# A change to a kernel

A Trainium2 kernel in raw Bass. Each change is traced through the code before it is run; then its result is given, and at the end why.

## The inputs

From the reference program:

~~~python
D_MODEL = 2048
BATCH = 1
SEQ = 256
DEPTH = 1
CHUNK = 64
D_MIX = D_MODEL
HEAD_DIM = 128
LRU_HEADS = 6
D_LRU = LRU_HEADS * HEAD_DIM
CONV_A = 4
LRU_C = 8.0
CONV_GROUPS = 4
D_CONV = CONV_GROUPS * HEAD_DIM
CONV_B = 3
SB_HEADS = 6
D_SB = SB_HEADS * HEAD_DIM
Q_BLOCK = 128
IN_SPLIT_SIZES = (D_LRU, D_LRU, D_CONV, D_CONV, D_CONV, D_SB, D_SB, D_SB)
D_IN = 2 * D_LRU + 3 * D_CONV + 3 * D_SB
N_GROUPS = 4
EXPERTS_PER_GROUP = 8
N_EXPERTS = N_GROUPS * EXPERTS_PER_GROUP
TOP_K = 2
D_EXPERT = 512
ROW_BLOCK = 128
EPS = 1e-6
kernel_name = 'hymba_style_rglru_shortconv_stickbreak_hiermoe'
_drawn_inputs = setup_inputs
def setup_inputs(seed: int = 0) -> dict:
    key = jax.random.key(seed)
    ks = jax.random.split(key, 24)
    f32 = jnp.float32
    nrm = lambda k, shape, sc: jax.random.normal(k, shape, f32) * sc
    u = jax.random.uniform(ks[9], (DEPTH, D_LRU), f32, minval=0.9, maxval=0.999)
    sig = u ** (1.0 / LRU_C)
    lam = jnp.log(sig) - jnp.log1p(-sig)
    return {
        'x': jax.random.normal(ks[0], (BATCH, SEQ, D_MODEL), f32),
        'norm_mix': 1.0 + nrm(ks[1], (DEPTH, D_MODEL), 0.1),
        'w_in': nrm(ks[2], (DEPTH, D_MODEL, D_IN), D_MODEL ** -0.5),
        'conv_a_w': nrm(ks[3], (DEPTH, CONV_A, D_LRU), CONV_A ** -0.5),
        'conv_a_b': nrm(ks[4], (DEPTH, D_LRU), 0.02),
        'lru_wa': nrm(ks[5], (DEPTH, LRU_HEADS, HEAD_DIM, HEAD_DIM), HEAD_DIM ** -0.5),
        'lru_ba': nrm(ks[6], (DEPTH, D_LRU), 0.02),
        'lru_wx': nrm(ks[7], (DEPTH, LRU_HEADS, HEAD_DIM, HEAD_DIM), HEAD_DIM ** -0.5),
        'lru_bx': nrm(ks[8], (DEPTH, D_LRU), 0.02),
        'lru_lam': lam,
        'conv_b_w': nrm(ks[10], (DEPTH, CONV_B, D_CONV), CONV_B ** -0.5),
        'q_norm': 1.0 + nrm(ks[11], (DEPTH, HEAD_DIM), 0.1),
        'k_norm': 1.0 + nrm(ks[12], (DEPTH, HEAD_DIM), 0.1),
        'mix_norm': 1.0 + nrm(ks[13], (DEPTH, D_MIX), 0.1),
        'w_out': nrm(ks[14], (DEPTH, D_MIX, D_MODEL), D_MIX ** -0.5),
        'norm_ffn': 1.0 + nrm(ks[15], (DEPTH, D_MODEL), 0.1),
        'w_router_group': nrm(ks[16], (DEPTH, D_MODEL, N_GROUPS), D_MODEL ** -0.5),
        'b_router_group': nrm(ks[17], (DEPTH, N_GROUPS), 0.01),
        'w_router_expert': nrm(ks[18], (DEPTH, D_MODEL, N_EXPERTS), D_MODEL ** -0.5),
        'b_router_expert': nrm(ks[19], (DEPTH, N_EXPERTS), 0.01),
        'w_gate': nrm(ks[20], (DEPTH, N_EXPERTS, D_MODEL, D_EXPERT), D_MODEL ** -0.5),
        'w_up': nrm(ks[21], (DEPTH, N_EXPERTS, D_MODEL, D_EXPERT), D_MODEL ** -0.5),
        'w_down': nrm(ks[22], (DEPTH, N_EXPERTS, D_EXPERT, D_MODEL), D_EXPERT ** -0.5),
    }
def setup_inputs(seed=0):
    import zlib
    import numpy as np
    out = dict(_drawn_inputs(seed))
    spreads = {}
    factors = {'lru_ba': 8.0, 'lru_bx': 8.0, 'b_router_group': 8.0, 'b_router_expert': 4.225}
    for name, (base, spread) in spreads.items():
        noise = np.random.default_rng([zlib.crc32(name.encode()), seed]).standard_normal(out[name].shape)
        drawn = base * np.exp(spread * noise) if base else spread * noise
        out[name] = __import__('jax').numpy.asarray(drawn.astype(out[name].dtype))
    for name, factor in factors.items():
        out[name] = (out[name] * factor).astype(out[name].dtype)
    return out
~~~

## The kernel

This version passes the check below. Parts that the changes do not touch are left out, as marked.

~~~python
from contextlib import ExitStack
import numpy as np
import concourse.bass as bass
from concourse import mybir
F32 = mybir.dt.float32
F32R = mybir.dt.float32r
BF16 = mybir.dt.bfloat16
I32 = mybir.dt.int32
ALU = mybir.AluOpType
ACT = mybir.ActivationFunctionType
AX = mybir.AxisListType.X
P = 128
# ... lines 13 to 15 left out
def hymba_layer(nc, x, norm_mix, w_in, conv_a_w, conv_a_b, lru_wa, lru_ba, lru_wx, lru_bx, lru_lam,
                conv_b_w, q_norm, k_norm, mix_norm, w_out, norm_ffn, w_router_group, b_router_group,
                w_router_expert, b_router_expert, w_gate, w_up, w_down, out):
    _, SEQ, D = x.shape
    TILES = SEQ // P
    KC = D // P
# ... lines 22 to 26 left out
    NE = w_router_expert.shape[2]
    EG = NE // NG
    F = w_gate.shape[3]
    FC = F // P
    assert (TILES, KC, FC, HA, HB, HC) == (2, 16, 4, 6, 4, 6)
    PW = 256
    PIECE = KC * PW * 4
    MIX_RING, MOE_RING = 4, 8
# ... lines 35 to 42 left out
    N_IN = len(order)
# ... lines 44 to 46 left out
    Y_ORDER = (3, 0, 1, 2)
    PARTS = 6
    SLOTS = 32
    QI = 4
    QUADS = NE // QI
# ... lines 52 to 55 left out
    DB = D // 4
    x_t = x[0].rearrange("(t p) d -> t p d", p=P)
    out_t = out[0].rearrange("(t p) d -> t p d", p=P)
# ... lines 59 to 62 left out
    w_down_p = w_down[0].rearrange("e (p c) n -> e p c n", c=FC)
    with ExitStack() as ctx:
        def sem(name):
            return ctx.enter_context(nc.semaphore(name))
        base = 16512
        def at(name, shape, dt, offset):
            return nc.alloc_sbuf_tensor_at(name, [P] + shape, dt, offset=base + offset)
        o_proj = 6 * PIECE + TILES * D * 4 + 2 * KC * SEQ * 4
# ... lines 71 to 73 left out
        ring = [at(f"ring{i}", [KC * PW], F32, ring_at[i]) for i in range(MOE_RING)]
        twin = [at(f"twin{j}", [2 * KC * PW], F32, ring_at[i]) for j, i in enumerate((6, 1, 3, 4))]
        o = 6 * PIECE
        x_acc = at("x_acc", [TILES, D], F32, o)
        conv_a = at("conv_a", [HA, SEQ], F32, o)
        lru_u = at("lru_u", [HA, SEQ], F32, o + HA * SEQ * 4)
        o += TILES * D * 4
# ... lines 81 to 84 left out
        x_exp = at("x_exp", [KC, QI * SLOTS], F32, o)
# ... lines 86 to 88 left out
        silu_sb = at("silu_sb", [FC, SLOTS], F32, o + 4096)
        hidT = at("hidT", [FC, SLOTS], F32, o + 4608)
        pick = at("pick", [TILES, QI, SLOTS], F32, o + 5120)
        pick_gate = at("pick_gate", [TILES, QI, SLOTS], F32, o + 6144)
# ... lines 93 to 96 left out
        y_item1 = at("y_item1", [DB], F32, o)
        give1 = at("give1", [TILES, P], F32, o + 2048)
        o += KC * SEQ * 4
        h_tok = at("h_tok", [TILES, D], F32, o)
        squares_x = at("squares_x", [TILES, D], F32, o + TILES * D * 4)
# ... lines 102 to 117 left out
        chosen = at("chosen", [TILES, QI, SLOTS], F32, o + 6 * SEQ * 4 + 5 * SEQ * 4)
        assert 2 * (NX + QI) * NE <= 5 * SEQ
        o += 12 * SEQ * 4
        ident = at("ident", [P], F32, o)
# ... lines 122 to 129 left out
        before = at("before", [P], BF16, o)
        ones_b = at("ones_b", [P], BF16, o + 256)
        fold = at("fold", [SLOTS], F32, o + 512)
        iota_s = at("iota_s", [SLOTS], F32, o + 640)
# ... lines 134 to 146 left out
        y_item0 = at("y_item0", [DB], F32, o + 2688)
# ... lines 148 to 151 left out
        y_item, give = [y_item0, y_item1], [give0, give1]
# ... lines 153 to 170 left out
        banks = ctx.enter_context(nc.psum_tensor("banks", [P, 8, 512], F32))
        bank = [banks[:, i, :] for i in range(8)]
        AUX = 4
        HEAD_ACT = (D // 2, D // 2 + D // 8)
# ... lines 175 to 180 stand in the diff
        starter_in = sem("starter_in")
        consts_ready = sem("consts_ready")
        hi_ready, lo_ready = sem("hi_ready"), sem("lo_ready")
        quarter_used = sem("quarter_used")
# ... lines 185 to 214 left out
        table_ready = sem("table_ready")
        piece_used = sem("piece_used")
        gate_folded, fold_full, further_done = sem("gate_folded"), sem("fold_full"), sem("further_done")
        gate_out, up_out = sem("gate_out"), sem("up_out")
# ... lines 219 to 224 stand in the diff
        MOE_ORDER = [6, 7] + [(N_MIX + i) % MIX_RING for i in range(MIX_RING)] + [4, 5]
        MIX_USES = [len(range(i, N_MIX, MIX_RING)) for i in range(MIX_RING)] + [0] * 4
        PER_QUAD = PARTS * QI
        assert PER_QUAD % MOE_RING == 0
# ... lines 229 to 231 left out
        def place_of(k, i):
            return MOE_ORDER[slot_of(PARTS * k + i)]
# ... lines 234 to 249 left out
        def apart(q, k, part):
            return closing_quad(q) and k == QI - 1 and part >= 1
        def first_piece(k, part, h):
            return PARTS * k + ((part + 2 * h) if part < 2 else 4 + h)
        def half_of(q, k, part, h):
            if first_quad(q):
                m = first_piece(k, part, h)
                return starter[:, :] if begun(m) else ring[MOE_ORDER[slot_of(m)]][:, :]
            if apart(q, k, part):
                return ring[half_place(q, k, part, h)][:, :]
            return twin[twin_of(k, part)][:, h * KC * PW:(h + 1) * KC * PW]
        def half_order(q):
            return [(0, 0), (1, 0), (0, 1), (1, 1)] if first_quad(q) else [(0, 0), (0, 1), (1, 0), (1, 1)]
        def piece_source(i, e):
# ... lines 264 to 269 stand in the diff
            return isinstance(q, int) and q == 1
        def closing_quad(q):
            return isinstance(q, int) and q == QUADS - 1
        U_PRM = 0
        U_QK = 1
# ... lines 275 to 277 left out
        U_PV = U_WT + HC
# ... lines 279 to 298 left out
        def _(sp):
            for t in range(TILES):
                sp.dma_start(x_acc[:, t, :], x_t[t]).then_inc(x_in[t], 16)
            sp.dma_start(gain_rows[0:KC, :], norm_mix[0].rearrange("(c p) -> c p", p=P)).then_inc(gain_in, 16)
            def parameters():
                sp.wait_ge(consts_ready, 1)
                for r, src in prm_sources:
                    sp.dma_start(prm_rows[r:r + src.shape[0], :], src).then_inc(par_in, 16)
            def router_parameters():
                sp.dma_start(w_rt[:, :, 0:NG], w_router_group[0].rearrange("(c p) g -> p c g", p=P)).then_inc(router_in, 16)
                sp.dma_start(w_rt[:, :, NG:], w_router_expert[0].rearrange("(c p) g -> p c g", p=P)).then_inc(router_in, 16)
                sp.dma_start(b_rt[:, 0:NG], b_router_group.to_broadcast([P, NG])).then_inc(router_in, 16)
                sp.dma_start(b_rt[:, NG:], b_router_expert.to_broadcast([P, NE])).then_inc(router_in, 16)
                sp.dma_start(gain_ffn[:, :], norm_ffn[0].rearrange("(p c) -> p c", c=KC)).then_inc(router_in, 16)
                sp.wait_ge(hT_full, KC // 2)
                sp.dma_start(lru_w[:, 0], lru_wa[0].rearrange("h i j -> i h j")).then_inc(lru_in, 16)
                sp.dma_start(lru_w[:, 1], lru_wx[0].rearrange("h i j -> i h j")).then_inc(lru_in, 16)
            for n in range(N_MIX):
                if n >= MIX_RING:
                    sp.wait_ge(lo_ready, 4 * (n - MIX_RING) + 4)
                dst = ring[n % MIX_RING][:, :].rearrange("p (c n) -> p c n", c=KC)
                if n < N_IN:
                    src = w_in_p[:, :, order[n] * P:order[n] * P + PW]
                else:
                    src = w_out_p[:, :, (n - N_IN) * PW:(n - N_IN + 1) * PW]
                if n == 0:
                    for k in range(4):
                        sp.dma_start(dst[:, 4 * k:4 * k + 4, :], src[:, 4 * k:4 * k + 4, :]).then_inc(
                            head_w[k] if k < 3 else piece_in[0], 16)
                else:
                    sp.dma_start(dst, src).then_inc(piece_in[n % MIX_RING], 16)
# ... lines 330 to 333 left out
                if n == N_IN + 1:
                    sp.wait_ge(lru_out, 1)
                    for t in range(TILES):
                        sp.dma_start(x_acc[:, t, :], x_t[t]).then_inc(x_again, 16)
            def quad(q, n_extra=None):
                def item_pieces(k, e):
                    for i in range(PARTS):
                        m = PARTS * k + i
                        if m < 2:
                            sp.wait_ge(y_split, 4)
                        elif m < 6:
                            sp.wait_ge(lo_ready, 4 * (N_MIX - 6 + m) + 4)
                        elif m == 6:
                            sp.wait_ge(quarter_used, 4 * N_MIX - 2)
                        elif m <= STARTER:
                            sp.wait_ge(quarter_used, 4 * N_MIX)
                        else:
                            sp.wait_ge(piece_used, m - STARTER if m <= STARTER + MOE_RING else m - MOE_RING + 1)
                        src = piece_source(i, e)
                        dst = starter if begun(m) else ring[place_of(k, i)]
                        sp.dma_start(dst[:, :].rearrange("p (c n) -> p c n", n=src.shape[2]),
                                     src).then_inc(starter_in if begun(m) else piece_in[place_of(k, i)], 16)
                def item_twins(k, e):
                    for part, whole in enumerate((w_gate_p, w_up_p, w_down_p)):
                        j = twin_of(k, part)
                        width = F if part < 2 else D
                        if second_quad(q) and 3 * k + part < 4:
                            sp.wait_ge(piece_used, max(slot_user(2 * j), slot_user(2 * j + 1)) + 1)
                        else:
                            sp.wait_ge(piece_used, q * PER_QUAD + 2 * (3 * k + part) - 6)
# ... lines 364 to 372 stand in the diff
                for k in range(QI):
                    if first_quad(q):
                        item_pieces(k, q * QI + k)
                    elif n_extra is None:
                        item_twins(k, q * QI + k)
                    else:
                        with sp.If(n_extra > (q - QUADS) * QI + k):
                            item_twins(k, sp.value_load(tab[0:1, bass.ds((q - QUADS) * QI + (k + 2), 1)],
# ... lines 381 to 383 left out
            with sp.Fori(2, QUADS - 1) as q:
                quad(q)
            quad(QUADS - 1)
            sp.wait_ge(table_ready, 1)
            n_extra = sp.value_load(tab[0:1, 0:1], min_val=0, max_val=NX - 1)
            with sp.If(n_extra > 0):
                with sp.Fori(QUADS, QUADS + XQ) as q:
# ... lines 391 to 401 stand in the diff
            def ordered(ins):
                steps[0] += 1
                ins.then_inc(pool_step, 1)
                pool.wait_ge(pool_step, steps[0])
            pool.memset(ident[:, :], 0.0)
# ... lines 407 to 414 left out
            pool.iota(iota_s[:, :], [[1, SLOTS]], base=1, channel_multiplier=0,
# ... lines 416 to 422 left out
            pool.affine_select(out=ident[:, :], in_=ident[:, :], compare_op=ALU.not_equal, fill=1.0,
# ... lines 424 to 426 left out
            for j in range(P // SLOTS):
# ... lines 428 to 430 left out
                pool.affine_select(out=fold[:, :], in_=fold[:, :], compare_op=ALU.not_equal, fill=1.0,
                                   base=-SLOTS * j, pattern=[[-1, SLOTS]], channel_multiplier=1)
                if j + 1 < P // SLOTS:
# ... lines 434 to 437 left out
            for t in range(TILES):
                pool.wait_ge(rstd1_ready, t + 1)
                for k in range(2, 4):
                    d = slice(k * D // 4, (k + 1) * D // 4)
                    pool.tensor_scalar(h_tok[:, t, d], x_acc[:, t, d], ssq[:, t, 2:3], None,
                                       ALU.mult).then_inc(h_late, 1)
            def square_blocks(dst, src, ready):
                pool.tensor_tensor(dst, src, src, ALU.mult).then_inc(ready, 1)
# ... lines 446 to 478 left out
            for k in range(N_OUT):
                pool.wait_ge(proj_free, N_IN + k + 1)
                rows = slice(k * PW // KC, (k + 1) * PW // KC)
                for t in range(TILES):
                    ins = pool.tensor_copy(x2_perm[:, t, :, rows].rearrange("p c k -> p k c"),
                                           x_acc[:, t, k * PW:(k + 1) * PW].rearrange("p (k c) -> p k c", c=KC))
                ins.then_inc(x2_perm_ready, 1)
        @block.scalar
        def _(act):
# ... lines 488 to 498 left out
            for t in range(TILES):
                act.wait_ge(x_in[t], 16)
                act.activation(squares_x[:, t, 0:HEAD_ACT[t]], x_acc[:, t, 0:HEAD_ACT[t]], ACT.Square,
                               accum_out=ssq[:, t, 4:5]).then_inc(ssq_ready, 1)
                act.wait_ge((head_sum, var_ready)[t], 1)
                act.activation(ssq[:, t, 2:3], ssq[:, t, 0:1], ACT.Sqrt, scale=1.0 / D,
                               bias=c_eps[:, 0:1]).then_inc((head_std, std_ready)[t], 1)
            act.wait_ge(rstd1_ready, 1)
            for k in range(2):
                d = slice(k * D // 4, (k + 1) * D // 4)
                act.activation(h_tok[:, 0, d], x_acc[:, 0, d], ACT.Copy, scale=ssq[:, 0, 2:3]).then_inc(h0_ready, 1)
            act.wait_ge(gain_full, 1)
            act.activation(gain_mix[:, :], bank[6][:, 0:KC], ACT.Copy).then_inc(gain_ready, 1)
# ... lines 512 to 520 left out
            def parameters():
                act.wait_ge(aux_full, U_PRM + 1)
                act.activation(prm[:, 0:R_ALL], aux(U_PRM)[:, 0:R_ALL], ACT.Copy).then_inc(aux_free, 1)
# ... lines 524 to 526 left out
            def split_high(n, quarters=range(4)):
                if 0 in quarters and n > 0:
                    act.wait_ge(piece_in[n % MIX_RING], 16 * (n // MIX_RING + 1))
                for k in quarters:
                    g = 4 * n + k
                    if n == 0:
                        act.wait_ge(head_w[k] if k < 3 else piece_in[0], 16)
# ... lines 534 to 536 left out
                    src = ring[n % MIX_RING][:, kk * 4 * PW:(kk + 1) * 4 * PW].rearrange("p (c n) -> p c n", c=4)
                    act.activation(w_hi[:, k], src, ACT.Copy).then_inc(hi_ready, 1)
            def empty_projection(n):
                act.wait_ge(quarter_used, 4 * n + 4)
                act.activation(proj_place(n), cross_part(n), ACT.Copy).then_inc(cross_out, 1)
            def stick_scores(b):
                z = scores[b][:, 0]
                act.wait_ge(aux_full, U_Z + 2 * b + 1)
                act.activation(z[:, :, P:3 * P], aux(U_Z + 2 * b)[:, :].rearrange("p (h k) -> p h k", h=2),
                               ACT.Copy, scale=float(P) ** -0.5).then_inc(aux_free, 1)
                act.wait_ge(aux_full, U_Z + 2 * b + 2)
                act.activation(z[:, :, 0:P], aux(U_Z + 2 * b + 1)[:, 0:2 * P].rearrange("p (h k) -> p h k", h=2),
                               ACT.Copy, scale=float(P) ** -0.5).then_inc(aux_free, 1)
# ... lines 550 to 563 left out
            def weights_transposed(h):
                act.wait_ge(aux_full, U_WT + h + 1)
                act.activation(scores[h // 2][:, 1, h % 2, :], aux(U_WT + h)[:, 0:3 * P], ACT.Copy).then_inc(aux_free, 1)
            def attention_out(b):
                act.wait_ge(aux_full, U_PV + b + 1)
                act.activation(proj[:, BLK_Q + 2 * b:BLK_Q + 2 * b + 2, :],
                               aux(U_PV + b)[:, :].rearrange("p (h k) -> p h k", h=2), ACT.Copy).then_inc(aux_free, 1)
# ... lines 571 to 700 left out
            def item_step(q, k):
                i = q * QI + k
                begins = first_quad(q) and k == 0
                act.wait_ge(piece_used, i * PARTS + half_order(q).index((0, 1)) + 1)
                if not begins:
                    act.wait_ge(fold_full, i)
                act.activation(gate_sb[:, :].rearrange("p (f k) -> p f k", f=FC),
                               b_gate[:, :].rearrange("p (k f) -> p f k", f=FC), ACT.Copy).then_inc(gate_out, 1)
# ... lines 709 to 711 left out
                act.activation(silu_sb[:, :, :], b_fold[:, 0:P].rearrange("p (f s) -> p f s", f=FC),
                               ACT.Silu).then_inc(silu_ready, 1)
                act.wait_ge(give_full, i + 1)
                if not (first_quad(q) and k < 2):
# ... lines 716 to 723 stand in the diff
                        item_step(q, k)
                    else:
                        with act.If(n_extra > (q - QUADS) * QI + k):
                            item_step(q, k)
            quad(0)
# ... lines 729 to 734 stand in the diff
                with act.Fori(QUADS, QUADS + XQ) as q:
                    with act.If(n_extra > (q - QUADS) * QI):
                        quad(q, n_extra)
        @block.vector
        def _(dve):
# ... lines 740 to 744 left out
            def token_rstd(round_):
# ... lines 746 to 750 left out
                ordered(dve.tensor_scalar(w, w, -0.5, 1.5, ALU.mult, ALU.add))
                ordered(dve.tensor_tensor(r, r, w, ALU.mult))
            for t in range(TILES):
# ... lines 754 to 756 left out
                ordered(dve.scalar_tensor_tensor(squares_x[:, t, HEAD_ACT[t]:], x_acc[:, t, HEAD_ACT[t]:], 1.0,
                                                 x_acc[:, t, HEAD_ACT[t]:], ALU.mult, ALU.mult, accum_out=part[:, 1:2]))
                dve.wait_ge(ssq_ready, t + 1)
                dve.tensor_tensor(total, part[:, 0:1], part[:, 1:2], ALU.add).then_inc((head_sum, var_ready)[t], 1)
                dve.wait_ge((head_sum, var_ready)[t], 1)
                ordered(dve.tensor_scalar(var, total, 1.0 / D, EPS, ALU.mult, ALU.add))
# ... lines 763 to 766 left out
                dve.scalar_tensor_tensor(r, w, 1.5, r, ALU.add, ALU.mult).then_inc(rstd1_ready, 1)
                dve.wait_ge(rstd1_ready, t + 1)
            for k in range(2):
                d = slice(k * D // 4, (k + 1) * D // 4)
                dve.tensor_scalar(h_tok[:, 1, d], x_acc[:, 1, d], ssq[:, 1, 2:3], None, ALU.mult).then_inc(h1_ready, 1)
# ... lines 772 to 781 left out
            def softplus_lam():
                dve.wait_ge(lam_exp, 1)
                e_, s_, s2 = lru_t[:, 1, :], lru_t[:, 0, :], lru_t[:, 2, :]
                ordered(dve.tensor_scalar(s_, e_, 2.0, None, ALU.add))
# ... lines 786 to 789 left out
                for k in range(8, 0, -1):
                    ordered(dve.scalar_tensor_tensor(lru_c[:, :], lru_c[:, :], 1.0 / (2 * k + 1), s2, ALU.add, ALU.mult))
                ordered(dve.scalar_tensor_tensor(lru_c[:, :], lru_c[:, :], 1.0, s_, ALU.add, ALU.mult))
                ordered(dve.tensor_scalar(s2, prm[:, R_LAM:R_LAM + HA], -1.0, 0.0, ALU.mult, ALU.max))
                ordered(dve.scalar_tensor_tensor(lru_c[:, :], lru_c[:, :], 2.0, s2, ALU.mult, ALU.add))
                ordered(dve.tensor_scalar(lru_c[:, :], lru_c[:, :], 2 * LRU_C, None, ALU.mult))
            def split_low(n, quarters=range(4)):
                for k in quarters:
# ... lines 798 to 802 left out
                    src = ring[n % MIX_RING][:, kk * 4 * PW:(kk + 1) * 4 * PW].rearrange("p (c n) -> p c n", c=4)
                    dve.tensor_tensor(w_lo[:, k], src, w_hi[:, k].bitcast(F32), ALU.subtract).then_inc(lo_ready, 1)
            def add_projection(n):
                dve.wait_ge(cross_out, n + 1)
                dve.tensor_tensor(proj_place(n), proj_place(n), main_part(n), ALU.add).then_inc(proj_free, 1)
# ... lines 808 to 816 left out
            def causal_conv(dst, src, taps, tap_col, bias_col, heads, dst0, src0):
                for h in heads:
                    d, s = dst[:, dst0 + h, :], src[:, src0 + h, :]
# ... lines 820 to 822 left out
                    else:
                        ins = dve.tensor_scalar(d, s, prm[:, last:last + 1],
                                                prm[:, bias_col + h:bias_col + h + 1], ALU.mult, ALU.add)
                for back in range(1, taps):
                    ordered(ins)
                    for h in heads:
                        d, s = dst[:, dst0 + h, :], src[:, src0 + h, :]
                        w = tap_col(taps - 1 - back, h)
                        ins = dve.scalar_tensor_tensor(d[:, back:], s[:, 0:SEQ - back], prm[:, w:w + 1],
                                                       d[:, back:], ALU.mult, ALU.add)
# ... lines 833 to 856 left out
            def y_split_low(k):
                dve.wait_ge(y_hi_ready, k + 1)
                for _, a, b in Y_RUNS[Y_ORDER[k]]:
                    place = slice(a + 4 * (k - Y_ORDER[k]), b + 4 * (k - Y_ORDER[k]))
# ... lines 861 to 868 left out
            def residual(k):
# ... lines 870 to 872 left out
                dst = x_acc[:, :, k * PW:(k + 1) * PW]
                ordered(dve.tensor_tensor(dst, dst, main_part(N_IN + k), ALU.add))
                dve.tensor_tensor(dst, dst, cross_part(N_IN + k), ALU.add).then_inc(proj_free, 1)
            y_, w_ = proj[:, BLK_XA:BLK_XA + HA, :], conv_a[:, :, :]
            for n in range(N_MIX):
# ... lines 878 to 911 left out
                if n == 15:
# ... lines 913 to 915 left out
                    dve.scalar_tensor_tensor(w_, w_, 1.0, y_, ALU.add, ALU.mult).then_inc(expm1_ready, 1)
# ... lines 917 to 942 left out
            dve.tensor_scalar(ssq[:, :, 1:2], ssq[:, :, 0:1], 1.0 / D, EPS, ALU.mult, ALU.add).then_inc(var_ready, 1)
# ... lines 944 to 1001 left out
            ordered(dve.tensor_tensor(t8, one1, one2, ALU.add))
# ... lines 1003 to 1006 left out
            dve.tensor_reduce(pg, g_exp, AX, ALU.add)
            ordered(dve.tensor_scalar(weight1, e_exp, 1.0, None, ALU.add))
# ... lines 1009 to 1013 left out
            ordered(dve.scalar_tensor_tensor(ranks, bank[5][:, 0:TT * NE].rearrange("p (t e) -> p t e", t=TT), 1.0,
                                             sel.rearrange("p t g j -> p t (g j)"), ALU.add, ALU.mult))
            def choose(q, mark):
                r = rank_item[:, :, bass.ds(q * QI, QI)]
                for t in range(TILES):
                    ins = dve.tensor_tensor(chosen[:, t], r[:, t].unsqueeze(2).to_broadcast([P, QI, SLOTS]),
                                            iota_s[:, :].unsqueeze(1).to_broadcast([P, QI, SLOTS]), ALU.is_equal)
# ... lines 1021 to 1025 left out
            def choose_gates(q):
                g = gate_item[:, :, bass.ds(q * QI, QI)]
                for t in range(TILES):
                    ins = dve.tensor_tensor(pick_gate[:, t], chosen[:, t],
                                            g[:, t].unsqueeze(2).to_broadcast([P, QI, SLOTS]), ALU.mult)
# ... lines 1031 to 1036 left out
            ordered(dve.tensor_tensor(one1, one1, one2, ALU.add))
# ... lines 1038 to 1046 left out
            def count_further_items():
                ordered(dve.tensor_scalar(incl, cnt, float(SLOTS), None, ALU.is_gt))
                for k in range(2, SEQ // SLOTS):
                    ordered(dve.scalar_tensor_tensor(incl, cnt, float(SLOTS * k), incl, ALU.is_gt, ALU.add))
                ordered(dve.tensor_copy(excl, incl))
                ordered(dve.tensor_tensor_scan(incl, excl, excl, 0.0, ALU.add, ALU.max))
# ... lines 1053 to 1056 left out
            def fill_table():
                ordered(dve.tensor_tensor(cr, mt, by_expert(iota_e[:, 0:NE]), ALU.mult))
                dve.tensor_reduce(ntab[:, 2:2 + M], cr, AX, ALU.add)
                ordered(dve.tensor_copy(ntab[:, 0:1], incl[:, NE - 1:NE]))
                ordered(dve.tensor_scalar(ntab[:, 1:2], ntab[:, 0:1], 0.0, float(QUADS - 1), ALU.is_gt, ALU.add))
                for k in range(1, XQ):
                    ordered(dve.scalar_tensor_tensor(ntab[:, 1:2], ntab[:, 0:1], float(QI * k), ntab[:, 1:2],
                                                     ALU.is_gt, ALU.add))
                dve.tensor_copy(tab[:, :], ntab[:, 0:2 + NX]).then_inc(table_ready, 1)
            def rank_further_items(t):
                ordered(dve.tensor_tensor(cr, by_item, by_expert(excl), ALU.subtract))
                ordered(dve.tensor_scalar(cr, cr, -float(SLOTS), -float(SLOTS), ALU.mult, ALU.add))
                ordered(dve.tensor_tensor(cr, cr, by_expert(rank_item[:, t, 0:NE]), ALU.add))
                ordered(dve.tensor_tensor(cr, cr, mt, ALU.mult))
                ordered(dve.tensor_reduce(rank_item[:, t, NE:NE + M], cr, AX, ALU.add))
                ordered(dve.tensor_tensor(cr, mt, by_expert(gate_item[:, t, 0:NE]), ALU.mult))
                ordered(dve.tensor_reduce(gate_item[:, t, NE:NE + M], cr, AX, ALU.add))
            further = [count_further_items, fill_table, lambda: rank_further_items(0), lambda: rank_further_items(1)]
            def gather_out(q):
                for b in range(4):
                    dve.wait_ge(gath_full, q * 4 + (b + 1))
                    if not first_quad(q) and b == 0:
                        dve.wait_ge(piece_used, q * PER_QUAD - 2)
# ... lines 1080 to 1083 left out
            def accumulate(i, t):
                for n in range(4):
                    dve.wait_ge(comb_full, i * 8 + (4 * t + n + 1))
                    dst = x_acc[:, t, n * DB:(n + 1) * DB]
                    dve.tensor_tensor(dst, dst, b_comb[n][:, :], ALU.add).then_inc(acc_done, 1)
            def item_step(q, k, further_quad=False):
                i = q * QI + k
                begins = first_quad(q) and k == 0
                if not begins and not further_quad:
                    accumulate(i - 1, 0)
                    accumulate(i - 1, 1)
                dve.wait_ge(piece_used, i * PARTS + 4)
                if not begins:
                    dve.wait_ge(fold_full, i)
                dve.tensor_copy(up_sb[:, :].rearrange("p (f k) -> p f k", f=FC),
                                b_up[:, :].rearrange("p (k f) -> p f k", f=FC)).then_inc(up_out, 1)
                dve.wait_ge(silu_ready, i + 1)
                if not begins:
                    dve.wait_ge(piece_used, i * PARTS)
                dve.wait_ge(fold_full, i + 1)
# ... lines 1104 to 1114 stand in the diff
                    choose(q, q + 1)
                    choose_gates(q)
                gather_out(q)
                if n_extra is None and not closing_quad(q):
                    choose(q + 1, q + 2)
                for k in range(QI):
# ... lines 1121 to 1124 left out
                    else:
                        with dve.If(n_extra > (q - QUADS) * QI + k):
                            item_step(q, k, True)
                if n_extra is None and not closing_quad(q):
                    dve.wait_ge(give_full, (q + 1) * QI)
                    choose_gates(q + 1)
            quad(0)
# ... lines 1132 to 1141 stand in the diff
                dve.tensor_copy(hidT[:, 0, 0:1], silu_sb[:, 0, 0:1]).then_inc(further_done, 1)
        @block.tensor
        def _(pe):
            def keep_clock(scratch, n):
                for _ in range(n):
                    pe.matmul(scratch[:, 0:P], ident[:, :], ident[:, :], start=True, stop=True)
            pe.wait_ge(consts_ready, 2)
            keep_clock(bank[7], 14)
            pe.wait_ge(gain_in, 16)
            pe.transpose(bank[6][:, 0:KC], gain_rows[0:KC, :], ident[0:KC, 0:KC]).then_inc(gain_full, 1)
            def transpose_h(t, k):
# ... lines 1153 to 1156 left out
                for j in (2 * k, 2 * k + 1):
                    for c in range(2):
                        ins = pe.transpose(bank[j][:, c * SEQ + t * P:c * SEQ + (t + 1) * P],
                                           h_tok[:, t, (2 * j + c) * P:(2 * j + c + 1) * P], ident[:, :])
                    if t == 1:
                        ins.then_inc(hT_full, 1)
            for k in range(2):
                transpose_h(0, k)
                keep_clock(bank[7], 2)
# ... lines 1166 to 1168 left out
            def piece(n, parity, kind):
                if not (isinstance(n, int) and n < 2):
                    pe.wait_ge(proj_free, n - 1)
                for k in range(4):
# ... lines 1173 to 1184 left out
                    for cc in range(4):
                        c = 4 * k + cc
                        for b in range(2):
                            dst = bank[2 * parity + b]
                            cols = slice(b * P, (b + 1) * P)
                            w_c, a_c = w_split[:, k, cc], (y_parts if kind == "y" else hT)[:, c]
                            stationary, moving = (w_c, a_c) if kind == "w" else (a_c, w_c)
                            pe.matmul(dst[:, 0:2 * PW], stationary[:, 0, cols], moving.rearrange("p s n -> p (s n)"),
                                      start=(k == 0 and cc == 0), stop=False)
                            ins = pe.matmul(dst[:, PW:2 * PW], stationary[:, 1, cols], moving[:, 0, :],
# ... lines 1195 to 1213 left out
            pe.transpose(aux(U_PRM)[:, 0:P], prm_rows[:, :], ident[:, :]).then_inc(aux_full, 1)
# ... lines 1215 to 1254 left out
            for h in range(HC):
                w = scores[h // 2][:, 0, h % 2, :]
                pe.wait_ge(w_ready, h // 2 + 1)
                for k in range(3):
                    ins = pe.transpose(use(U_WT + h)[:, k * P:(k + 1) * P], w[:, k * P:(k + 1) * P], ident[:, :])
                ins.then_inc(aux_full, 1)
            piece(16, 0, "w")
            for b in range(HC // 2):
                for hh in range(2):
# ... lines 1264 to 1266 left out
                    dst = use(U_PV + b)
                    pe.matmul(dst[:, hh * SEQ:(hh + 1) * SEQ], v_tok[:, 0, h * P:(h + 1) * P], wT[:, 0:SEQ],
                              start=True, stop=False)
                    ins = pe.matmul(dst[:, hh * SEQ + P:(hh + 1) * SEQ], v_tok[:, 1, h * P:(h + 1) * P],
# ... lines 1271 to 1282 left out
            def transpose_x2(k):
# ... lines 1284 to 1288 left out
                for c in range(2):
                    for t in range(TILES):
                        ins = pe.transpose(bank[AUX + k % 2][:, c * SEQ + t * P:c * SEQ + (t + 1) * P],
                                           x_acc[:, t, (2 * k + c) * P:(2 * k + c + 1) * P], ident[:, :])
# ... lines 1293 to 1315 left out
            keep_clock(bank[0], 20)
# ... lines 1317 to 1322 left out
            keep_clock(bank[0], 10)
            def outputs_written(i):
                pe.wait_ge(y_out_act, i)
                pe.wait_ge(y_out_dve, i)
            def landed(q, k, part, h):
                if first_quad(q):
                    m = first_piece(k, part, h)
                    if begun(m):
                        pe.wait_ge(starter_in, 16)
                    else:
# ... lines 1333 to 1346 stand in the diff
            def gather(q, blocks=range(4), further_quad=False):
                if first_quad(q):
# ... lines 1349 to 1355 stand in the diff
                    for c in range(4):
                        for t in range(TILES):
                            ins = pe.matmul(b_gath[b % 2][:, c * P:(c + 1) * P], x2_perm[:, t, 4 * b + c, :],
                                            pick[:, t].rearrange("p i s -> p (i s)"), start=(t == 0), stop=(t == 1))
                    ins.then_inc(gath_full, 1)
            def item_step(q, k, further_quad=False):
                i = q * QI + k
                begins = first_quad(q) and k == 0
                ends = closing_quad(q) and k == QI - 1
                defers = not begins and not further_quad
                cols = slice(SLOTS * k, SLOTS * (k + 1))
                def fold_part(part, to):
                    for f in range(FC):
                        ins = pe.matmul(to[:, f * SLOTS:(f + 1) * SLOTS],
# ... lines 1370 to 1372 left out
                for step, (part, h) in enumerate(half_order(q)):
                    if begins and step == 2:
                        gather(q, range(2, 4))
                    weights = half_of(q, k, part, h)
                    landed(q, k, part, h)
                    dst = (b_gate, b_up)[part]
                    if h == 0 and not begins:
                        pe.wait_ge((gate_out, up_out)[part], i)
                    for cc in range(H):
# ... lines 1382 to 1385 left out
                        ins = pe.matmul(dst[SLOTS * j:SLOTS * (j + 1), :], x_exp[:, c, cols],
                                        weights[:, cc * F:(cc + 1) * F], start=(c < 4), stop=(c >= KC - 4))
                    ins.then_inc(piece_used, 1)
                    if step == 0 and defers:
                        if k == 0:
                            pe.wait_ge(gath_out, q * 4 + 4)
                        combine(i - 1, 0, (k - 1) % 2)
                    if step == 2 and defers:
                        combine(i - 1, 1, (k - 1) % 2)
                    if (part, h) == (0, 1):
                        pe.wait_ge(pick_gate_ready, q + 1)
                        if not begins:
                            pe.wait_ge(hid_ready, i)
                            pe.wait_ge(give_ready, i)
                        for t in range(TILES):
                            for n in range(4):
                                ins = pe.matmul(b_fold[SLOTS * n:SLOTS * (n + 1), (2 + t) * P:(3 + t) * P],
                                                pick_gate[:, t, k, :], ident[:, :], start=True, stop=True)
                        ins.then_inc(give_full, 1)
                        pe.wait_ge(gate_out, i + 1)
                        fold_part(gate_sb, b_fold).then_inc(gate_folded, 1)
                pe.wait_ge(up_out, i + 1)
# ... lines 1408 to 1414 stand in the diff
                if ends:
                    keep_clock(b_up, 3)
# ... lines 1417 to 1426 stand in the diff
                        for n in range(4):
                            ins = pe.matmul(b_down[SLOTS * n:SLOTS * (n + 1), :], hidT[:, f, :],
                                            weights[:, ff * D + n * DB:ff * D + (n + 1) * DB],
# ... lines 1430 to 1437 stand in the diff
                else:
                    gather(q, further_quad=n_extra is not None)
                for k in range(QI):
                    if n_extra is None:
                        item_step(q, k)
                    else:
                        with pe.If(n_extra > (q - QUADS) * QI + k):
                            item_step(q, k, True)
            quad(0)
# ... lines 1447 to 1457 stand in the diff
_INS = ['x', 'norm_mix', 'w_in', 'conv_a_w', 'conv_a_b', 'lru_wa', 'lru_ba', 'lru_wx', 'lru_bx', 'lru_lam',
        'conv_b_w', 'q_norm', 'k_norm', 'mix_norm', 'w_out', 'norm_ffn', 'w_router_group', 'b_router_group',
        'w_router_expert', 'b_router_expert', 'w_gate', 'w_up', 'w_down']
def kernel(**inputs):
# ... lines 1462 to 1465 left out
    for name in _INS:
        a = np.ascontiguousarray(inputs[name])
        arrays[f"in_{name}"] = a
        args.append(nc.dram_tensor(f"in_{name}", a.shape, mybir.dt.from_np(a.dtype), kind="ExternalInput").ap())
    args.append(nc.dram_tensor("out_0", inputs["x"].shape, F32, kind="ExternalOutput").ap())
# ... lines 1471 to 1473 left out
~~~

## The check

Each version is built for the chip and then run in the instruction-level simulator with its race detector on. The run must end, and the outputs must be finite and agree with the reference within bounds. A version can fail by a data race, a semaphore race, a deadlock, NaN or inf, wrong values, a read of memory that it has not written, or a refusal by the build. The simulator fills memory that was never written with NaN and refuses most reads of bytes that still belong to an earlier tile.

## Change 1, to the kernel above

~~~diff
--- before.py
+++ after.py
@@ -175,6 +175,7 @@
         b_gate, b_up, b_fold = bank[0], bank[1], bank[2]
         b_down = bank[3]
         b_gath, b_up_fold, b_comb = [bank[4], bank[5]], bank[4], bank[4:8]
+        b_kept = [b_fold, b_down]
         x_in, par_in, router_in = [sem(f"x_in{t}") for t in range(TILES)], sem("par_in"), sem("router_in")
         lru_in, x_again, out_done = sem("lru_in"), sem("x_again"), sem("out_done")
         piece_in = [sem(f"piece_in{i}") for i in range(MOE_RING)]
@@ -219,6 +220,7 @@
         silu_ready, hid_ready = sem("silu_ready"), sem("hid_ready")
         y_out_act, y_out_dve = sem("y_out_act"), sem("y_out_dve")
         comb_full, acc_done = sem("comb_full"), sem("acc_done")
+        y_last_act, y_last_dve, acc_last_act = sem("y_last_act"), sem("y_last_dve"), sem("acc_last_act")
         gath_full, gath_out = sem("gath_full"), sem("gath_out")
         chosen_made, pick_ready, pick_gate_ready = sem("chosen_made"), sem("pick_ready"), sem("pick_gate_ready")
         give_full, give_ready = sem("give_full"), sem("give_ready")
@@ -264,6 +266,12 @@
             if i < 4:
                 return (w_gate_p, w_up_p)[i % 2][e][:, (i // 2) * H:(i // 2 + 1) * H, :]
             return w_down_p[e][:, (i - 4) * (FC // 2):(i - 3) * (FC // 2), :]
+        def column_half(e, h):
+            return w_down_p[e][:, :, h * (D // 2):(h + 1) * (D // 2)]
+        def last_item(q, k):
+            return closing_quad(q) and k == QI - 1
+        LAST = NE - 1
+        ACC_ACT = 2
         def first_quad(q):
             return isinstance(q, int) and q == 0
         def second_quad(q):
@@ -364,9 +372,9 @@
                         if apart(q, k, part):
                             for h in range(2):
                                 place = MOE_ORDER[2 * j + h]
-                                sp.dma_start(ring[place][:, :].rearrange("p (c n) -> p c n", n=width),
-                                             piece_source((part + 2 * h) if part < 2 else 4 + h, e)).then_inc(
-                                                 piece_in[place], 16)
+                                src = piece_source(part + 2 * h, e) if part < 2 else column_half(e, h)
+                                sp.dma_start(ring[place][:, :].rearrange("p (c n) -> p c n", n=src.shape[2]),
+                                             src).then_inc(piece_in[place], 16)
                         else:
                             sp.dma_start(twin[j][:, :].rearrange("p (c n) -> p c n", n=width),
                                          whole[e]).then_inc(piece_in[MOE_ORDER[2 * j]], 16)
@@ -391,11 +399,15 @@
                     with sp.If(n_extra > (q - QUADS) * QI):
                         quad(q, n_extra)
                 sp.wait_ge(further_done, 1)
-            for b in range(8):
-                t, n = b // 4, b % 4
-                sp.wait_ge(acc_done, (NE - 1) * 8 + (b + 1))
-                sp.dma_start(out_t[t][:, n * DB:(n + 1) * DB], x_acc[:, t, n * DB:(n + 1) * DB]).then_inc(out_done, 16)
-            sp.wait_ge(out_done, 16 * 8)
+            for t in range(TILES):
+                sp.wait_ge(acc_done, LAST * 8 + 2 * (t + 1))
+                sp.dma_start(out_t[t][:, 0:2 * DB], x_acc[:, t, 0:2 * DB]).then_inc(out_done, 16)
+            for t in range(TILES):
+                sp.wait_ge(acc_last_act, t + 1)
+                sp.dma_start(out_t[t][:, 3 * DB:4 * DB], x_acc[:, t, 3 * DB:4 * DB]).then_inc(out_done, 16)
+                sp.wait_ge(acc_done, LAST * 8 + 4 + (t + 1))
+                sp.dma_start(out_t[t][:, 2 * DB:3 * DB], x_acc[:, t, 2 * DB:3 * DB]).then_inc(out_done, 16)
+            sp.wait_ge(out_done, 16 * 6)
         @block.gpsimd
         def _(pool):
             steps = [0]
@@ -716,8 +728,19 @@
                     act.wait_ge(comb_full, (i - 1) * 8)
                 act.activation(give[k % 2][:, :, :], b_fold[:, 2 * P:4 * P].rearrange("p (t s) -> p t s", t=TILES),
                                ACT.Copy).then_inc(give_ready, 1)
+                if last_item(q, k):
+                    return
                 act.wait_ge(piece_used, i * PARTS + 6)
                 act.activation(y_item[k % 2][0:P // 2, :], b_down[0:P // 2, :], ACT.Copy).then_inc(y_out_act, 1)
+            def last_outputs():
+                act.wait_ge(piece_used, LAST * PARTS + 5)
+                act.activation(y_item[1][:, 0:DB // 2], b_down[:, 0:DB // 2], ACT.Copy).then_inc(y_out_act, 1)
+                act.wait_ge(comb_full, LAST * 8)
+                act.wait_ge(piece_used, LAST * PARTS + 6)
+                act.activation(y_item[0][:, 0:DB // 2], b_gate[:, 0:DB // 2], ACT.Copy).then_inc(y_last_act, 1)
+                for t in range(TILES):
+                    act.wait_ge(comb_full, LAST * 8 + 4 + 2 * (t + 1))
+                    act.activation(x_acc[:, t, 3 * DB:4 * DB], b_kept[t][:, :], ACT.Copy).then_inc(acc_last_act, 1)
             def quad(q, n_extra=None):
                 for k in range(QI):
                     if n_extra is None:
@@ -729,6 +752,7 @@
             with act.Fori(1, QUADS - 1) as q:
                 quad(q)
             quad(QUADS - 1)
+            last_outputs()
             act.wait_ge(table_ready, 1)
             n_extra = act.value_load(tab[0:1, 0:1], min_val=0, max_val=NX - 1)
             with act.If(n_extra > 0):
@@ -1104,11 +1128,27 @@
                 dve.tensor_tensor(hidT[:, :, :], silu_sb[:, :, :],
                                   b_up_fold[:, 0:P].rearrange("p (f s) -> p f s", f=FC),
                                   ALU.mult).then_inc(hid_ready, 1)
+                if last_item(q, k):
+                    return
                 dve.wait_ge(piece_used, i * PARTS + 6)
                 dve.tensor_copy(y_item[k % 2][P // 2:P, :], b_down[P // 2:P, :]).then_inc(y_out_dve, 1)
                 if further_quad:
                     accumulate(i, 0)
                     accumulate(i, 1)
+            def last_outputs():
+                dve.wait_ge(piece_used, LAST * PARTS + 5)
+                dve.tensor_copy(y_item[1][:, DB // 2:], b_down[:, DB // 2:]).then_inc(y_out_dve, 1)
+                for t in range(TILES):
+                    for n in range(2):
+                        dve.wait_ge(comb_full, LAST * 8 + 2 * t + n + 1)
+                        dst = x_acc[:, t, n * DB:(n + 1) * DB]
+                        dve.tensor_tensor(dst, dst, b_comb[2 * t + n][:, :], ALU.add).then_inc(acc_done, 1)
+                dve.wait_ge(piece_used, LAST * PARTS + 6)
+                dve.tensor_copy(y_item[0][:, DB // 2:], b_gate[:, DB // 2:]).then_inc(y_last_dve, 1)
+                for t in range(TILES):
+                    dve.wait_ge(comb_full, LAST * 8 + 4 + 2 * t + 1)
+                    dst = x_acc[:, t, 2 * DB:3 * DB]
+                    dve.tensor_tensor(dst, dst, b_comb[t][:, :], ALU.add).then_inc(acc_done, 1)
             def quad(q, n_extra=None):
                 if n_extra is not None:
                     dve.wait_ge(give_full, q * QI)
@@ -1132,10 +1172,10 @@
             with dve.Fori(1, QUADS - 1) as q:
                 quad(q)
             quad(QUADS - 1)
-            accumulate(NE - 1, 0)
-            accumulate(NE - 1, 1)
+            last_outputs()
             n_extra = dve.value_load(tab[0:1, 0:1], min_val=0, max_val=NX - 1)
             with dve.If(n_extra > 0):
+                dve.wait_ge(acc_last_act, TILES)
                 with dve.Fori(QUADS, QUADS + XQ) as q:
                     with dve.If(n_extra > (q - QUADS) * QI):
                         quad(q, n_extra)
@@ -1333,14 +1373,15 @@
                         pe.wait_ge(piece_in[MOE_ORDER[slot_of(m)]], 16 * (uses_of(m) + MIX_USES[MOE_ORDER[slot_of(m)]]))
                 elif h == 0 or apart(q, k, part):
                     pe.wait_ge(piece_in[half_place(q, k, part, h)], half_landed(q, k, part, h))
-            def combine(i, t, par):
+            def combine(i, t, par, further_quad=False):
                 outputs_written(i + 1)
                 pe.wait_ge(give_ready, i + 1)
+                by_act = ACC_ACT if further_quad else 0
                 for n in range(4):
                     if t == 1:
-                        pe.wait_ge(acc_done, i * 8 + n + 1)
+                        pe.wait_ge(acc_done, i * 8 + n + 1 - by_act)
                     elif not (isinstance(i, int) and i == 0):
-                        pe.wait_ge(acc_done, i * 8 + n - 3)
+                        pe.wait_ge(acc_done, i * 8 + n - 3 - by_act)
                     rows = slice(SLOTS * n, SLOTS * (n + 1))
                     pe.matmul(b_comb[n][:, :], give[par][rows, t, :], y_item[par][rows, :],
                               start=True, stop=True).then_inc(comb_full, 1)
@@ -1349,7 +1390,7 @@
                     pe.wait_ge(x2_perm_ready, N_OUT)
                 pe.wait_ge(pick_ready, q + 1)
                 if not first_quad(q):
-                    pe.wait_ge(acc_done, (q * QI - (0 if further_quad else 1)) * 8)
+                    pe.wait_ge(acc_done, q * QI * 8 - (ACC_ACT if further_quad else 8))
                 for b in blocks:
                     if not (first_quad(q) and b < 2):
                         pe.wait_ge(gath_out, q * 4 + (b - 1))
@@ -1408,7 +1449,7 @@
                 if defers:
                     pe.wait_ge(acc_done, i * 8 - 3)
                 elif further_quad:
-                    pe.wait_ge(acc_done, i * 8)
+                    pe.wait_ge(acc_done, i * 8 - ACC_ACT)
                 if k == 0:
                     pe.wait_ge(gath_out, q * 4 + 4)
                 fold_part(up_sb, b_up_fold).then_inc(fold_full, 1)
@@ -1417,10 +1458,10 @@
                 pe.wait_ge(hid_ready, i + 1)
                 if not begins:
                     outputs_written(i)
+                if ends:
+                    return
                 for h in range(2):
                     weights = half_of(q, k, 2, h)
-                    if ends and h == 1:
-                        keep_clock(b_up, 6)
                     landed(q, k, 2, h)
                     for ff in range(FC // 2):
                         f = h * (FC // 2) + ff
@@ -1430,8 +1471,43 @@
                                             start=(f == 0), stop=(f == FC - 1))
                     ins.then_inc(piece_used, 1)
                 if further_quad:
-                    combine(i, 0, k % 2)
-                    combine(i, 1, k % 2)
+                    combine(i, 0, k % 2, True)
+                    combine(i, 1, k % 2, True)
+            def last_down(h):
+                q, k = QUADS - 1, QI - 1
+                weights = half_of(q, k, 2, h).rearrange("p (f n) -> p f n", f=FC)
+                dst = (b_down, b_gate)[h]
+                landed(q, k, 2, h)
+                for ff in range(FC // 2):
+                    for n in range(2):
+                        for fh in range(2):
+                            rows = slice(SLOTS * (2 * n + fh), SLOTS * (2 * n + fh + 1))
+                            f = fh * (FC // 2) + ff
+                            ins = pe.matmul(dst[rows, :], hidT[:, f, :], weights[:, f, n * DB:(n + 1) * DB],
+                                            start=(ff == 0), stop=(ff == FC // 2 - 1))
+                ins.then_inc(piece_used, 1)
+            def last_combine(h):
+                for t in range(TILES):
+                    for n in range(2):
+                        rows = slice(2 * SLOTS * n, 2 * SLOTS * (n + 1))
+                        dst = (b_comb[2 * t + n] if h == 0 else b_comb[t] if n == 0 else b_kept[t])
+                        if h == 1 and n == 0:
+                            pe.wait_ge(acc_done, LAST * 8 + t + 1)
+                        pe.matmul(dst[:, :], give[1][rows, t, :], y_item[1 - h][rows, :],
+                                  start=not (h == 1 and n == 1), stop=True).then_inc(comb_full, 1)
+            def last_outputs():
+                last_down(0)
+                pe.wait_ge(acc_done, LAST * 8)
+                pe.wait_ge(give_ready, LAST + 1)
+                outputs_written(LAST + 1)
+                last_combine(0)
+                for t in range(TILES):
+                    pe.matmul(b_kept[t][:, :], ident[:, :], x_acc[:, t, 3 * DB:4 * DB], start=True, stop=False)
+                keep_clock(b_up, 4)
+                last_down(1)
+                pe.wait_ge(y_last_act, 1)
+                pe.wait_ge(y_last_dve, 1)
+                last_combine(1)
             def quad(q, n_extra=None):
                 if first_quad(q):
                     gather(q, range(2))
@@ -1447,11 +1523,11 @@
             with pe.Fori(1, QUADS - 1) as q:
                 quad(q)
             quad(QUADS - 1)
-            combine(NE - 1, 0, 1)
-            combine(NE - 1, 1, 1)
+            last_outputs()
             pe.wait_ge(table_ready, 1)
             n_extra = pe.value_load(tab[0:1, 0:1], min_val=0, max_val=NX - 1)
             with pe.If(n_extra > 0):
+                pe.wait_ge(acc_last_act, TILES)
                 with pe.Fori(QUADS, QUADS + XQ) as q:
                     with pe.If(n_extra > (q - QUADS) * QI):
                         quad(q, n_extra)
~~~

### Trace

1. The diff, hunk by hunk.
- `b_kept = [b_fold, b_down]` names banks 2 and 3.
- Three semaphores are added: `y_last_act`, `y_last_dve`, `acc_last_act`.
- `column_half`, `last_item`, `LAST` (31) and `ACC_ACT` (2) are added.
- SP: the last item's down halves are loaded as column halves into the same ring places.
- SP: the output goes out in six DMAs instead of eight.
- ACT: item 31 skips its `y_item` copy, and `last_outputs` copies column halves of `b_down` and `b_gate`, then writes `x_acc` block 3 from banks 2 and 3.
- DVE: `last_outputs` does the other column halves and six adds, in place of the two `accumulate` calls.
- PE: `combine`, `gather` and `item_step` lower some `acc_done` targets by 2. `last_down`, `last_combine` and `last_outputs` replace the end.
- DVE and PE wait on `acc_last_act` before the further quads.

2. Shapes of the column halves. `w_down_p[e][:, :, h * (D // 2):...]` is [128, 4, 1024], or 4096 elements, which equals `KC * PW`. With n=1024 the ring rearranges to [128, 4, 1024]. The reader's `rearrange("p (f n) -> p f n", f=FC)` gives the same layout. Gate and up halves keep a width of 512 from `src.shape[2]`. This agrees.

3. Does `piece_used` still count correctly? Item 31 starts at 186. The four gate and up steps take it to 190, `last_down(0)` to 191 and `last_down(1)` to 192. The waits `LAST * PARTS + 5` and `+ 6` are 191 and 192. The total stays 192, so the further quads' ring waits keep their numbers.

4. Arithmetic of `last_down` and `last_combine`. For n=0, fh=0, rows 0:32 take f=0 then f=1. For n=0, fh=1, rows 32:64 take f=2 then f=3. For n=1, rows 64:128 do the same for the next 512 columns.

`start=(ff == 0)` opens each quadrant separately, and the Trainium skill's PSUM page clears bits per bank and quadrant, so the four groups do not erase one another.

`give[1]` holds the same transposed gates in all four quadrants, so a K=64 product over rows 0:64 adds the two partials. Block 2h+n results, as intended.

5. The seeded groups in banks 2 and 3. `pe.matmul(b_kept[t][:, :], ident[:, :], x_acc[:, t, 3 * DB:4 * DB], start=True, stop=False)` seeds through PE, so the written-bits are set. The later product with `start=False` adds. Between them PE writes only bank 1 (`keep_clock`), bank 0 (`last_down(1)`) and banks 4 and 5.

Could the seed overwrite live data? ACT's reads of `b_fold` end before `give_ready` 32, and the reads of `b_down` end before `outputs_written(32)`. Both are waited for. `x_acc` block 3 is final for item 30 at `acc_done` 248, also waited for.

6. `acc_done` by hand. Item 31's DVE step brings it to 248. The first four adds give 249 to 252, and the last two give 253 and 254.
- SP waits for 250, 252, 253 and 254, each naming the right blocks.
- PE's second combine waits for 249 before bank 4 and 250 before bank 5, which are the adds that read those banks.
- `comb_full` goes 249 to 252, then 253 to 256. DVE waits for 253 and 255, ACT for 254 and 256, matching the loop order t then n.

7. Further quads. At q=8 `gather` waits for 256−2=254, which is reached. At i=32, `combine` with t=1, n=0 waits for 256+1−2=255, the first add of item 32. After item 32 the count is 262, and item 33 waits for 264−2=262. The offset stays constant.

`y_out_act` reaches 32 with 31 ordinary copies plus one, so `outputs_written(32)` and the later targets hold. PE and DVE wait for both ACT writes of `x_acc`. No cycle appears.

8. Reuse of `y_item`. `y_item[1]` was last read by item 29's combine, which PE finished before producing count 191. `y_item[0]` was read by item 30's combine, finished before 192. Matmuls complete in program order on the TensorE page, so both overwrites are ordered. Neither rewrite races in SBUF.

9. Bank 0 and bank 4 as PE destinations. `last_down(1)` writes `b_gate` after `gate_out` 32, which `item_step` waits for before folding. `last_combine(0)` writes bank 4 after `hid_ready` 32, so DVE's read of `b_up_fold` is over. Both are ordered.

10. Two engines now read `b_down`. The old lines were `b_down[0:P // 2, :]` on ACT and `b_down[P // 2:P, :]` on DVE: one bank, but quadrants 0 and 1 against quadrants 2 and 3.

The new lines are, on ACT, `act.activation(y_item[1][:, 0:DB // 2], b_down[:, 0:DB // 2], ACT.Copy)` and, on DVE, `dve.tensor_copy(y_item[1][:, DB // 2:], b_down[:, DB // 2:])`. Both cover all 128 partitions of bank 3.

Is one ordered after the other? Each is preceded by the same wait, `piece_used` at 191. ACT's result is signalled on `y_out_act` and DVE's on `y_out_dve`, and only PE waits for those. Both engines can start as soon as PE's increment lands.

The PSUM page says ScalarE and VectorE accesses to one bank and quadrant at once are a collision, reads against reads and disjoint columns included. Nothing closes this.

11. The second pair has the same form. ACT reads `b_gate[:, 0:DB // 2]` and DVE reads `b_gate[:, DB // 2:]`, both released by `piece_used` 192. ACT's additional wait `comb_full` 248 was met long before. DVE may still be adding item 31's first half, but no semaphore keeps the two reads apart.

12. The final reads use separate banks: DVE reads 4 and 5 while ACT reads 2 and 3. PE's next writes go to banks not then being read, and within each `last_combine` the row tiles at 0 and 64 write different banks; bank 5, which the two calls write from different row tiles, is rewritten only after the wait for `acc_done` 250. Those are clean.

13. Weighing. Counts, shapes, arithmetic and buffer reuse all hold. The fault found is the unordered access by ACT and DVE to the same bank and quadrants, first in bank 3, then in bank 0. The values themselves would come out right if the reads did not disturb each other. The remaining doubt is whether the detector counts two reads of disjoint columns as a bank conflict; otherwise the version should pass. The forecast is a PSUM bank conflict reported at the `b_down` copies.

Verdict before the run: it fails with a data race (chance of passing: 40 in 100).

### Result

The version failed with a data race.

~~~text
PsumBankConflict: PSUM bank conflict (core 0): Activation READ(banks) and the earlier DVE READ(banks) both use PSUM bank 3, partitions 0-31, and nothing orders them: the earlier instruction is DVE instruction #807 and engine Activation is only synchronized with DVE instructions through #806.
Prior Instruction I-2893 : DVE TensorCopy wait:S[piece_used]>=191 out=[dt.float32@y_item1_77_set+256:[[512, 128], [1, 256]]] in=[dt.float32@banks_set+1792:[[4096, 128], [1, 256]]]  update:S[y_out_dve]++1
Current Instruction I-1447 : ACT Activation wait:S[piece_used]>=191 out=[dt.float32@y_item1_77_set:[[512, 128], [1, 256]]] in=[dt.float32@banks_set+1536:[[4096, 128], [1, 256]], 0, 1, 0] func=ActivationFunctionType.Copy  update:S[y_out_act]++1
~~~

## Trying a fix

Step 10 found this: at `piece_used` 191, ACT I-1447 (`out` `y_item1`, columns 0-255) and DVE I-2893 (columns 256-511) read bank 3 unordered. Step 11's `b_gate` pair repeats it. Both need disjoint quadrants; splitting by partition keeps both engines copying, whereas a semaphore would serialise them.

~~~diff
--- before.py
+++ after.py
@@ -735,8 +735,8 @@
             def last_outputs():
                 act.wait_ge(piece_used, LAST * PARTS + 5)
-                act.activation(y_item[1][:, 0:DB // 2], b_down[:, 0:DB // 2], ACT.Copy).then_inc(y_out_act, 1)
+                act.activation(y_item[1][0:P // 2, :], b_down[0:P // 2, :], ACT.Copy).then_inc(y_out_act, 1)
                 act.wait_ge(comb_full, LAST * 8)
                 act.wait_ge(piece_used, LAST * PARTS + 6)
-                act.activation(y_item[0][:, 0:DB // 2], b_gate[:, 0:DB // 2], ACT.Copy).then_inc(y_last_act, 1)
+                act.activation(y_item[0][0:P // 2, :], b_gate[0:P // 2, :], ACT.Copy).then_inc(y_last_act, 1)
                 for t in range(TILES):
                     act.wait_ge(comb_full, LAST * 8 + 4 + 2 * (t + 1))
@@ -1138,5 +1138,5 @@
             def last_outputs():
                 dve.wait_ge(piece_used, LAST * PARTS + 5)
-                dve.tensor_copy(y_item[1][:, DB // 2:], b_down[:, DB // 2:]).then_inc(y_out_dve, 1)
+                dve.tensor_copy(y_item[1][P // 2:P, :], b_down[P // 2:P, :]).then_inc(y_out_dve, 1)
                 for t in range(TILES):
                     for n in range(2):
@@ -1145,5 +1145,5 @@
                         dve.tensor_tensor(dst, dst, b_comb[2 * t + n][:, :], ALU.add).then_inc(acc_done, 1)
                 dve.wait_ge(piece_used, LAST * PARTS + 6)
-                dve.tensor_copy(y_item[0][:, DB // 2:], b_gate[:, DB // 2:]).then_inc(y_last_dve, 1)
+                dve.tensor_copy(y_item[0][P // 2:P, :], b_gate[P // 2:P, :]).then_inc(y_last_dve, 1)
                 for t in range(TILES):
                     dve.wait_ge(comb_full, LAST * 8 + 4 + 2 * t + 1)
~~~

ACT now reads quadrants 0 and 1, DVE quadrants 2 and 3, in both banks. The two copies still cover each 128 by 512 item. Counts and space stay the same, and PE waits for both semaphores before any product reads the item. The chief risk is a second fault after this early stop, perhaps in the seeded groups or the `acc_done` offsets; recounting them shows none, so a pass is likely. Chance of passing: 89 in 100.

The patched version passed the check.

The run confirms that the row split closes the reported conflict in bank 3. The patched version was not run on a chip. The `b_gate` pair was patched in the same try, so no run shows that pair failing or its hunks alone; the code gives it the same fault. This is a cure without added order: the two copies may still overlap. Only the column split of the copies is given up, and the column halves of the down weights remain.

## Why change 1 failed

The deciding rule comes from the Trainium skill's PSUM page: two engines on one bank and 32-partition quadrant at the same time conflict, reads against reads and disjoint columns included.

In the kernel before the change, `b_down[0:P // 2, :]` and `b_down[P // 2:P, :]` kept the two engines in different quadrants.

On a chip the two copies may overlap. By the same page that raises `PSUM_COLLISION` and mostly corrupts the reads, so a chip would be harmed (not run).

The trace in hindsight. Steps 10 and 11 decided it, and both hold: they set the new column split against the shared waits.

The other counts stand when recounted: `piece_used` 31 × 6 = 186, then 190, 191 and 192; `acc_done` 248 to 254; `comb_full` 248 to 256; further-quad waits 254, 255 and 262.

The first result settles step 13's doubt: the detector does count two reads of disjoint columns. The pass shows that, once both pairs are patched, the check finds no further fault. The `b_gate` pair in bank 0 was not reported by a run, and the patched version no longer has it.

To carry over. When a change splits a PSUM evacuation between ScalarE and VectorE under one wait, check that the split is by 32-partition quadrant or by bank, or that a semaphore orders one access after the other. Two unordered accesses to one bank and quadrant can collide, even when both are reads and their columns are disjoint.
